# A change to a kernel

A Trainium2 kernel in raw Bass. Each change is traced through the code before it is run; then its result is given, and at the end why.

## The inputs

From the reference program:

~~~python
D_MODEL = 1024
BATCH = 1
SEQ = 512
DEPTH = 1
GRID_W = 64
N_MEM = 256
EPS = 1e-6
Q_BLOCK = 128
NA_HEADS = 8
NA_HEAD_DIM = 64
NA_WIN_R = 8
NA_WIN_C = 16
MLA_HEADS = 8
MLA_NOPE = 64
MLA_ROPE = 32
MLA_V = 64
MLA_Q_RANK = 384
MLA_KV_RANK = 256
ROPE_BASE = 10000.0
MEM_HEADS = 4
MEM_HEAD_DIM = 128
N_EXPERTS = 16
EC_FACTOR = 2
EXPERT_FF = 1024
NA_W = NA_HEADS * NA_HEAD_DIM
MLA_W = MLA_HEADS * MLA_V
MEM_W = MEM_HEADS * MEM_HEAD_DIM
N_BRANCH = 3
IN_SIZES = [NA_W, NA_W, NA_W, MLA_Q_RANK, MLA_KV_RANK, MLA_ROPE, MEM_W, N_BRANCH * D_MODEL]
IN_COLS = int(sum(IN_SIZES))
IN_SPLITS = [int(v) for v in np.cumsum(IN_SIZES)[:-1]]
kernel_name = 'hybrid_na_mla_mem_ec_block'
_drawn_inputs = setup_inputs
def setup_inputs(seed: int = 0) -> dict:
    key = jax.random.key(seed)
    ks = jax.random.split(key, 24)
    L = DEPTH
    nrm = lambda k, shape: jax.random.normal(k, shape, jnp.float32)
    w = lambda k, shape, fan_in: nrm(k, shape) * (fan_in ** -0.5)
    gain = lambda k, shape: 1.0 + 0.05 * nrm(k, shape)
    return {
        'x': nrm(ks[0], (BATCH, SEQ, D_MODEL)),
        'mem': nrm(ks[1], (BATCH, N_MEM, D_MODEL)),
        'g_mix': gain(ks[2], (L, D_MODEL)),
        'w_in': w(ks[3], (L, D_MODEL, IN_COLS), D_MODEL),
        'na_rpb': 0.1 * nrm(ks[4], (L, NA_HEADS, 2 * NA_WIN_R - 1, 2 * NA_WIN_C - 1)),
        'mla_q_norm': gain(ks[5], (L, MLA_Q_RANK)),
        'w_mla_uq': w(ks[6], (L, MLA_Q_RANK, MLA_HEADS * (MLA_NOPE + MLA_ROPE)), MLA_Q_RANK),
        'mla_kv_norm': gain(ks[7], (L, MLA_KV_RANK)),
        'w_mla_ukv': w(ks[8], (L, MLA_KV_RANK, MLA_HEADS * (MLA_NOPE + MLA_V)), MLA_KV_RANK),
        'g_mem': gain(ks[9], (L, D_MODEL)),
        'w_mem_kv': w(ks[10], (L, D_MODEL, 2 * MEM_W), D_MODEL),
        'w_o_na': w(ks[11], (L, NA_W, D_MODEL), NA_W),
        'w_o_mla': w(ks[12], (L, MLA_W, D_MODEL), MLA_W),
        'w_o_mem': w(ks[13], (L, MEM_W, D_MODEL), MEM_W),
        'w_out': w(ks[14], (L, D_MODEL, D_MODEL), D_MODEL),
        'g_ffn': gain(ks[15], (L, D_MODEL)),
        'w_router': w(ks[16], (L, D_MODEL, N_EXPERTS), D_MODEL),
        'b_router': 0.01 * nrm(ks[17], (L, N_EXPERTS)),
        'w_gate': w(ks[18], (L, N_EXPERTS, D_MODEL, EXPERT_FF), D_MODEL),
        'w_up': w(ks[19], (L, N_EXPERTS, D_MODEL, EXPERT_FF), D_MODEL),
        'w_down': w(ks[20], (L, N_EXPERTS, EXPERT_FF, D_MODEL), EXPERT_FF),
        'g_final': gain(ks[21], (D_MODEL,)),
    }
def setup_inputs(seed=0):
    import zlib
    import numpy as np
    out = dict(_drawn_inputs(seed))
    spreads = {}
    factors = {'g_mix': 3.988,
     'na_rpb': 4.811,
     'mla_q_norm': 8.0,
     'mla_kv_norm': 8.0,
     'g_mem': 7.014,
     'b_router': 64.0,
     'g_ffn': 8.0}
    for name, (base, spread) in spreads.items():
        noise = np.random.default_rng([zlib.crc32(name.encode()), seed]).standard_normal(out[name].shape)
        drawn = base * np.exp(spread * noise) if base else spread * noise
        out[name] = __import__('jax').numpy.asarray(drawn.astype(out[name].dtype))
    for name, factor in factors.items():
        out[name] = (out[name] * factor).astype(out[name].dtype)
    return out
~~~

## The kernel

This version passes the check below. Parts that the changes do not touch are left out, as marked.

~~~python
from contextlib import ExitStack
import numpy as np
import concourse.bass as bass
from concourse import mybir
F32 = mybir.dt.float32
F32R = mybir.dt.float32r
U32 = mybir.dt.uint32
ACT = mybir.ActivationFunctionType
ALU = mybir.AluOpType
AX = mybir.AxisListType
P = 128
D = 1024
S = 512
GRID_W = 64
ROWS = S // GRID_W
N_MEM = 256
EPS = 1e-6
NA_HEADS, NA_DIM = 8, 64
WIN_R, WIN_C = 8, 16
MLA_HEADS, NOPE, ROPE, MLA_V = 8, 64, 32, 64
Q_RANK, KV_RANK = 384, 256
ROPE_BASE = 10000.0
MEM_HEADS, MEM_DIM = 4, 128
N_EXP, FF = 16, 1024
CAP = 2 * S // N_EXP
NA_W = NA_HEADS * NA_DIM
MEM_W = MEM_HEADS * MEM_DIM
MLA_QK = NOPE + ROPE
KB = D // P
TB = S // P
MB = N_MEM // P
PAIRS = N_EXP // 2
HALF = D // 2
C_Q, C_K, C_V = 0, NA_W, 2 * NA_W
C_CQ = 3 * NA_W
C_CKV = C_CQ + Q_RANK
C_KR = C_CKV + KV_RANK
C_QM = C_KR + ROPE
C_GATE = C_QM + MEM_W
MASKED = -1.0e30
QUARTERS = 4
NORM_PARTS = 8
LOWEST = -3.0e38
G_MIX, G_MEM, G_Q, G_KV, G_FFN = 0, KB, 2 * KB, 2 * KB + 3, 2 * KB + 5
GAIN_ROWS = 3 * KB + 5
COLS_PER_TILE = P // ROWS
RPB_R, RPB_C = 2 * WIN_R - 1, 2 * WIN_C - 1
TOEP_U = 3 * COLS_PER_TILE
RPB_PITCH, RPB_PAD = 64, 16
RPB_BUF = ROWS * NA_HEADS * ROWS * RPB_PITCH
SLOT_FIRST, SLOT_PREV, SLOT_MID, SLOT_NEXT, SLOT_LAST = range(5)
SLOTS = [(SLOT_FIRST, 0, True, False), (SLOT_PREV, -1, True, False), (SLOT_MID, 0, True, True),
         (SLOT_NEXT, 1, False, True), (SLOT_LAST, 0, False, True)]
def key_tiles(qb):
    return list(range(max(qb - 1, 0), min(qb + 1, TB - 1) + 1))
def table_slots(qb):
    if qb == 0:
        return SLOT_FIRST, SLOT_NEXT - SLOT_FIRST, 2
    if qb == TB - 1:
        return SLOT_PREV, SLOT_LAST - SLOT_PREV, 2
    return SLOT_PREV, 1, 3
def plan():
    jobs, steps = [], []
    def job(src, c0, n, kb):
        jobs.append((src, c0, n, kb))
        return len(jobs) - 1
    def tile(kind, args, j=None):
        steps.append(("tile", kind, args, j, 0))
    def pieces(kind, args, j, n_k, n):
        cuts = list(range(0, n_k, n))
        return ([[("part", kind, args, j, k, k + n)] for k in cuts[:-1]]
                + [[("tile", kind, args, j, cuts[-1])]])
    def weave(phase, numbers, fillers):
        n = 0
        for i, u in enumerate(numbers):
            steps.append(("unit", u, phase))
            end = len(fillers) * (i + 1) // len(numbers)
            for f in fillers[n:end]:
                steps.extend(f)
            n = end
    steps += [("rms", "mem"), ("split", 0, 0, QUARTERS)]
    for kb in range(KB):
        tile("memT", (kb,))
    steps += [("split", 1, 0, QUARTERS), ("rms", "x")]
    for c in range(2):
        j = job("mem_kv", 256 * c, 256, KB)
        for i in range(2):
            tile("kmem", (2 * c + i, i), j)
        steps.append(("end", j))
    for c in range(2):
        j = job("mem_kv", MEM_W + 256 * c, 256, KB)
        for m in range(MB):
            tile("vmem", (m, c), j)
            for kb in range(2):
                tile("nT", (2 * (MB * c + m) + kb,))
        steps.append(("end", j))
    for kind, c0 in (("qna", C_Q), ("kna", C_K)):
        for c in range(2):
            j = job("in", c0 + 256 * c, 256, KB)
            for i in range(2):
                tile(kind, (2 * c + i, i), j)
            steps.append(("end", j))
    for c in range(2):
        j = job("in", C_V + 256 * c, 256, KB)
        for t in range(TB):
            tile("vna", (t, c), j)
        steps.append(("end", j))
    na, mem, mla = (FIRST_UNIT[b] for b in ("na", "mem", "mla"))
    woven = []
    for kind, c0, i0, n in (("cq", C_CQ, 0, 1), ("cq", C_CQ + P, 1, 2), ("qmem", C_QM, 0, 2), ("qmem", C_QM + 256, 2, 2)):
        j = job("in", c0, P * n, KB)
        for i in range(n):
            if (kind, i0 + i) == ("qmem", 1):
                woven.append([("tile", "ssq", ("q",), None, 0)])
                norm_q = len(woven) + 1
            woven += pieces(kind, (i0 + i, i), j, KB, 2)
        woven[-1].append(("end", j))
    for n in range(NORM_PARTS + 3):
        woven[norm_q + n].append(("norm", "q", n))
    weave(0, range(na, mem), woven)
    j = job("in", C_CKV, 256, KB)
    woven = []
    for i in range(2):
        woven += pieces("ckv", (i, i), j, KB, 2)
    woven[-1].append(("end", j))
    woven[2].append(("rope_load",))
    norms = [("norm", "kv", n) for n in range(NORM_PARTS + 2)]
    woven += [[("tile", "ssq", ("kv",), None, 0)], [("latent", 0, 3)] + norms[:2], norms[2:5], norms[5:8], norms[8:]]
    weave(0, range(mem, mla + DRAIN), woven)
    j = job("in", C_KR - NOPE, MLA_QK, KB)
    tile("kpe", (), j)
    steps += [("end", j), ("latent", 3, 5), ("rotate_key",)]
    j = job("uq", 0, 4 * MLA_QK, Q_RANK // P)
    j_kv = job("ukv", 0, 1024, KV_RANK // P)
    for i in range(4):
        tile("uq", (i, i), j)
    steps.append(("end", j))
    j = job("uq", 4 * MLA_QK, 4 * MLA_QK, Q_RANK // P)
    for i in range(3):
        tile("uk", (i,), j_kv)
    for i in range(4):
        tile("uq", (4 + i, i), j)
        tile("uk", (3 + i,), j_kv)
    tile("uk", (7,), j_kv)
    woven = [[("tile", "vmla", (t,), j_kv, 0)] for t in range(TB)]
    woven[-1] += [("end", j_kv), ("end", j)]
    weave(1, range(mla, mla + COPY_LAG), woven)
    weave(1, range(mla + COPY_LAG, len(UNITS) + DRAIN), [])
    for n, (br, wo) in enumerate(((0, "o_na"), (2, "o_mem"), (1, "o_mla"))):
        for half in range(2):
            j = job(wo, 512 * half, 512, 4)
            for i in range(4):
                tile("o", (br, i), j)
            steps.append(("end", j))
            for c in range(2):
                j = job("in", C_GATE + br * D + 512 * half + 256 * c, 256, KB)
                for i in range(2):
                    tile("gate", (n, 4 * half + 2 * c + i, i), j)
                steps.append(("end", j))
    for c in range(4):
        j = job("out", 256 * c, 256, KB)
        for t in range(TB):
            tile("out", (t, c), j)
        steps.append(("end", j))
        for kb in range(2 * c - 4, 2 * c - 2):
            if kb >= 0:
                steps.append(("route", kb))
        for kb in range(2 * c - 2, 2 * c):
            if kb >= 0:
                steps.append(("turn_h", kb))
    for kb in (4, 5):
        steps.append(("route", kb))
    for kb in (6, 7):
        steps.append(("turn_h", kb))
    for kb in (6, 7):
        steps.append(("route", kb))
    ordered, queued = [], []
    for n, st in enumerate(steps):
        if st[0] == "end":
            ordered += queued
            queued = []
            if st[1] + 2 < len(jobs):
                if any(later[0] == "unit" for later in steps[n + 1:n + 6]):
                    queued = [("split", st[1] + 2, q, q + 1) for q in range(QUARTERS)]
                else:
                    ordered.append(("split", st[1] + 2, 0, QUARTERS))
            continue
        if queued and (st[0] == "latent" or st[0] in ("tile", "part") and st[3] == queued[0][1]):
            ordered += queued
            queued = []
        ordered.append(st)
        if queued and st[0] == "unit":
            ordered.append(queued.pop(0))
    steps = ordered
    return jobs, steps
def units_of(branch):
    if branch == "mem":
        return [(branch, g, qb, None) for g in range(2) for qb in range(TB)]
    return [(branch, g, qb, hp) for g in range(4) for qb in range(TB) for hp in range(2)]
UNITS, FIRST_UNIT, GROUPS = [], {}, []
for _br in ("na", "mem", "mla"):
    FIRST_UNIT[_br] = len(UNITS)
    UNITS += units_of(_br)
    _n = 4 if _br == "mem" else 8
    GROUPS += [(_br, g, u, u + _n) for g, u in enumerate(range(FIRST_UNIT[_br], len(UNITS), _n))]
NORM_LAG, TURN_LAG, COPY_LAG, VALUE_LAG, OUT_LAG = 1, 2, 3, 4, 5
DRAIN = OUT_LAG
PHASES = [(0, FIRST_UNIT["mla"]), (FIRST_UNIT["mla"], len(UNITS))]
def unit_at(step, lag=0):
    _, i, phase = step
    first, end = PHASES[phase]
    return i - lag if first <= i - lag < end else None
def group_ending(step, lag):
    u = unit_at(step, lag)
    return next((n for n, g in enumerate(GROUPS) if u is not None and g[3] - 1 == u), None)
def copier(u):
    return int(u % 4 == 3)
def copies_until(u, which):
    return sum(copier(v) == which for v in range(u))
def group_of(u):
    return next(n for n, g in enumerate(GROUPS) if g[2] <= u < g[3])
def width_of(branch, qb):
    return P * len(key_tiles(qb)) if branch == "na" else S
def build(nc, ins, out):
    jobs, steps = plan()
    n_jobs = len(jobs)
    acc_of, part_acc, y_acc, bank_of = {}, {}, {}, {}
    n_acc = 0
    banks = [0, 1, 2]
    open_tile, open_y = None, None
    for n, st in enumerate(steps):
        if st[0] in ("tile", "part"):
            if st[4] == 0:
                open_tile = (banks.pop(0), [])
            open_tile[1].append(n)
            if st[0] == "tile":
                acc_of[n] = n_acc
                part_acc.update((m, n_acc) for m in open_tile[1])
                bank_of[n_acc] = open_tile[0]
                banks.append(open_tile[0])
                n_acc += 1
        elif st[0] == "unit" and unit_at(st, VALUE_LAG) is not None:
            u = unit_at(st, VALUE_LAG)
            br, _, qb, hp = UNITS[u]
            if br == "mem":
                if qb == TB - 1:
                    y_acc[group_of(u)] = n_acc
                    for _ in range(2):
                        bank_of[n_acc] = banks.pop(0)
                        banks.append(bank_of[n_acc])
                        n_acc += 1
            elif hp == 1:
                if qb == 0:
                    open_y = banks.pop(0)
                if qb == TB - 1:
                    y_acc[group_of(u)] = n_acc
                    bank_of[n_acc] = open_y
                    banks.append(open_y)
                    n_acc += 1
    use_of = {a: sum(bank_of[b] == bank_of[a] for b in range(a)) for a in range(n_acc)}
    def uses_until(b, n):
        return sum(bank_of[a] == b for a in range(n))
    acc_at = {}
    for n, st in enumerate(steps):
        if st[0] == "tile":
            acc_at[(st[1],) + st[2]] = acc_of[n]
    job_end = {st[3]: acc_of[n] + 1 for n, st in enumerate(steps) if st[0] == "tile" and st[3] is not None}
    last_gate = max(a for k, a in acc_at.items() if k[0] == "gate")
    n_phase = [y_acc[5] + 2, y_acc[9] + 1]
    with ExitStack() as ctx:
        base = -(-nc.sbuf_base // 64) * 64
        def at(name, shape, off, dt=F32):
            return nc.alloc_sbuf_tensor_at(name, shape, dt, offset=base + off)
        K = 1024
# ... lines 275 to 330 left out
        R = 176 * K
# ... lines 332 to 354 left out
        SM = 206 * K
# ... lines 356 to 366 left out
        bank = [ctx.enter_context(nc.psum_tensor(f"bank{i}", [P, 512], F32)) for i in range(8)]
        ACC, SC, TR = bank[0:3], bank[3:6], bank[6:8]
        rpb_rows = nc.dram_tensor("rpb_rows", (ROWS, NA_HEADS * ROWS, RPB_PITCH), F32, kind="Internal").ap()
        hn_rows = nc.dram_tensor("hn_rows", (S, D), F32, kind="Internal").ap()
        def sem(name):
            return ctx.enter_context(nc.semaphore(name))
        gains_in, rpb_zeroed, rpb_in, toep_in = (sem(x) for x in ("gains_in", "rpb_zeroed", "rpb_in", "toep_in"))
        mem_in = [sem(f"mem_in{m}") for m in range(MB)]
        x_in = [sem(f"x_in{t}") for t in range(TB)]
        rope_in, bias_in, resid_in, route_in = (sem(x) for x in ("rope_in", "bias_in", "resid_in", "route_in"))
        raw_in = [sem(f"raw_in{i}") for i in range(2)]
        w_hi_ready, w_lo_ready = sem("w_hi_ready"), sem("w_lo_ready")
# ... lines 379 to 384 left out
        sq_ready, latent_hi = sem("sq_ready"), sem("latent_hi")
        latent_ready, rope_ready, kpe_spread = sem("latent_ready"), sem("rope_ready"), sem("kpe_spread")
        score_done, max_done, exp_done, p_ready, t_done = (sem(x) for x in ("score_done", "max_done", "exp_done", "p_ready", "t_done"))
        pt_done = [sem("pt_done_act"), sem("pt_done_dve")]
# ... lines 389 to 408 left out
        def job_shape(j):
            return jobs[j][3], jobs[j][2]
        def w_view(t, j):
            kb, n = job_shape(j)
            return t[:, 0:kb * n].rearrange("p (k n) -> p k n", k=kb)
        def wait_read(eng, n):
            for b in range(3):
                if uses_until(b, n) > 0:
                    eng.wait_ge(acc_free[b], uses_until(b, n))
        def wait_tile_read(eng, a):
            eng.wait_ge(acc_free[bank_of[a]], use_of[a] + 1)
        def wait_acc_bank(eng, a):
            if use_of[a] > 0:
                eng.wait_ge(acc_free[bank_of[a]], use_of[a])
        def quarters(j, q, end):
            n = jobs[j][2] * jobs[j][3] // QUARTERS
            return slice(n * q, n * end)
        def y_part(parts, br, g, hp):
            return parts[{"na": 0, "mla": 1, "mem": 2}[br], 2 * g + hp if br == "mem" else g]
        def probs_out(eng, u, which):
            br, _, qb, hp = UNITS[u]
            g = group_of(u)
            eng.wait_ge(t_done, u + 1)
            first = next(v for v in range(GROUPS[g][2], GROUPS[g][3]) if copier(v) == which)
            if u == first and GROUPS[g][:2] == ("mla", 0):
                eng.wait_ge(acc_done, acc_at["vmla", TB - 1] + 1)
            elif u == first and g >= 2:
                eng.wait_ge(acc_done, y_acc[g - 2] + (2 if GROUPS[g - 2][0] == "mem" else 1))
            buf = probs_t[g % 2]
            cols = slice(P * qb, P * qb + P)
            if br == "mem":
                dst = buf[:, :, 0:2, cols]
                src = TR[u % 2][:].rearrange("p (a b n) -> p a b n", a=2, b=2)
            else:
                nk = width_of(br, qb) // P
                dst = buf[:, hp, 0:nk, cols]
                src = TR[u % 2][:, 0:nk * P].rearrange("p (b n) -> p b n", b=nk)
            if which == 0:
                eng.activation(dst, src, ACT.Copy).then_inc(pt_done[0], 1)
            else:
                eng.tensor_copy(dst, src).then_inc(pt_done[1], 1)
        def tok_banks(t):
            return (bank[2], bank[3]) if t % 2 == 0 else (bank[6], bank[7])
        block = ctx.enter_context(nc.Block())
        @block.sync
        def _(sp):
            def load_job(j):
                src, c0, n, kb = jobs[j]
                if j >= 2:
                    sp.wait_ge(w_lo_ready, QUARTERS * (j - 1))
                sp.dma_start(w_view(w_raw[j % 2], j),
                             w_src[src][:, c0:c0 + n].rearrange("(k p) n -> p k n", p=P)).then_inc(raw_in[j % 2], 16)
            for m in range(MB):
                sp.dma_start(mem_tok[:, m, :], ins["mem"][0, P * m:P * m + P, :]).then_inc(mem_in[m], 16)
            load_job(0)
            for row, name, n in ((G_MIX, "g_mix", KB), (G_MEM, "g_mem", KB), (G_Q, "mla_q_norm", 3),
# ... lines 465 to 492 left out
            def load_gate_up(e, i, c):
                src = ins[("w_gate", "w_up")[c // 2]][0, e, (c % 2) * 512:(c % 2 + 1) * 512, :]
                sp.dma_start(gu_w[i][c][:], src.rearrange("(k p) n -> p k n", p=P)).then_inc(gu_in[i][c], 16)
            def load_down(e, c):
                src = ins["w_down"][0, e, c * 512:(c + 1) * 512, :]
                sp.dma_start(down_w[c][:], src.rearrange("(k p) n -> p k n", p=P)).then_inc(down_in[c], 16)
# ... lines 499 to 512 left out
            def next_gate_up(j, i, m):
                sp.wait_ge(chunk_used, 6 * j + (3 * i - 5 + m))
                load_gate_up(2 * j + i, i, 2 * m)
                sp.wait_ge((gate_mm, up_mm)[m], 2 * j + (i - 1))
                load_gate_up(2 * j + i, i, 2 * m + 1)
            def next_down(j, i):
                sp.wait_ge(chunk_used, 6 * j + 3 * i)
                load_down(2 * j + i, 0)
                sp.wait_ge(down_mm, 2 * j + i)
                load_down(2 * j + i, 1)
# ... lines 523 to 543 left out
        def _(pool):
# ... lines 545 to 571 left out
            pool.wait_ge(rope_ready, 1)
            pool.wait_ge(exp_done, FIRST_UNIT["mla"])
            pool.wait_ge(acc_done, n_phase[0])
            for h in range(MLA_HEADS):
# ... lines 576 to 588 left out
        def _(act):
            def split_hi(j, q, end):
                if q == 0:
                    act.wait_ge(raw_in[j % 2], 16 * (j // 2 + 1))
                    if j >= 2:
                        act.wait_ge(acc_done, job_end[j - 2])
                part = quarters(j, q, end)
                act.activation(w_hi[j % 2][:, part], w_raw[j % 2][:, part], ACT.Copy).then_inc(w_hi_ready, end - q)
            def root_table(n):
                act.activation(stat[:, 61 + n:62 + n], eps_col[:], ACT.Sqrt)
            def rms(which):
                tok, loaded, s0, cnt = (mem_tok, mem_in, 0, MB) if which == "mem" else (x_tok, x_in, MB, TB)
                for t in range(cnt):
                    act.wait_ge(loaded[t], 16)
                    if s0 + t > 0:
                        act.wait_ge(sumsq_done, s0 + t)
                    act.activation(junk[:], tok[:, t, :], ACT.Square, accum_out=stat[:, s0 + t:s0 + t + 1]).then_inc(sumsq_done, 1)
                act.wait_ge(sumsq_done, s0 + cnt)
                act.activation(stat[:, 8 + s0:8 + s0 + cnt], stat[:, s0:s0 + cnt], ACT.Sqrt, scale=1.0 / D, bias=eps_col[:]).then_inc(root_done, 1)
            act.wait_ge(const_ready, 2)
            root_table(0)
            act.wait_ge(zeros_ready, 1)
            act.dma_start(rpb_rows.rearrange("a b n -> (a b n)").rearrange("(p n) -> p n", p=P), rpb_zeros[:]).then_inc(rpb_zeroed, 16)
            n_hi = n_copy = n_out = n_gate = 0
            n_units = 0
            for n, st in enumerate(steps):
                if st[0] == "split":
                    split_hi(*st[1:])
                    continue
                if st[0] == "rms":
                    rms(st[1])
                    continue
                if st[0] == "rope_load":
                    act.wait_ge(max_done, FIRST_UNIT["mem"])
                    act.dma_start(rope_cs[NOPE:MLA_QK, 0, :], ins["rope_cos"]).then_inc(rope_in, 16)
                    act.dma_start(rope_cs[NOPE:MLA_QK, 1, :], ins["rope_sin"]).then_inc(rope_in, 16)
                    continue
                if st[0] == "latent":
                    act.wait_ge(latent_ready, 3 if st[1] == 0 else 8)
                    act.wait_ge(acc_done, y_acc[4] + 2 if st[1] == 0 else n_phase[0])
                    for i in range(st[1], st[2]):
                        dst, src = (cq_hi[:, i, :], c_q[:, i, :]) if i < 3 else (ckv_hi[:, i - 3, :], c_kv[:, i - 3, :])
                        act.activation(dst, src, ACT.Copy).then_inc(latent_hi, 1)
                    continue
                if st[0] in ("route", "part", "rotate_key", "norm"):
                    continue
                if st[0] == "turn_h":
                    kb = st[1]
                    act.wait_ge(hnt_ps, kb + 1)
                    if kb >= 2:
                        act.wait_ge(routed, kb - 1)
                    act.activation(hn_t[kb % 2][:], TR[kb % 2][:], ACT.Copy, scale=gain_t[:, G_FFN + kb:G_FFN + kb + 1]).then_inc(hnt_ready, 1)
                    continue
                if st[0] == "unit":
                    u = unit_at(st, COPY_LAG)
                    if u is not None and copier(u) == 0:
                        probs_out(act, u, 0)
                    u = unit_at(st)
                    if u is not None:
                        br, _, qb, _ = UNITS[u]
                        act.wait_ge(max_done, u + 1)
                        if u >= 3:
                            act.wait_ge(t_done, u - 2)
                        w = width_of(br, qb)
                        src = probs[u % 3] if br == "na" else SC[u % 3]
                        if br == "mem":
                            for hp in range(2):
                                part = slice(256 * hp, 256 * hp + 256)
# ... lines 657 to 663 left out
                    if g is not None:
                        br = GROUPS[g][0]
                        for hp in range(2 if br == "mem" else 1):
                            a = y_acc[g] + hp
                            act.wait_ge(acc_done, a + 1)
# ... lines 669 to 705 left out
                elif kind == "vna":
                    t, c = args
                    act.wait_ge(table_ready, 1)
                    act.activation(v_na[:, t, 256 * c:256 * c + 256], ps[:, 0:256], ACT.Copy).then_inc(acc_free[bank_of[a]], 1)
                elif kind == "qmem":
                    act.activation(q_mem[:, args[0], :], ps[:], ACT.Copy, scale=MEM_DIM ** -0.5).then_inc(acc_free[bank_of[a]], 1)
                elif kind in ("cq", "ckv"):
                    i = args[0]
                    if kind == "ckv":
                        act.wait_ge(acc_done, acc_at["ssq", "q"] + 1)
                    act.activation(square[i][:], ps[:], ACT.Square).then_inc(sq_ready, 1)
                    dst = c_q if kind == "cq" else c_kv
                    act.activation(dst[:, i, :], ps[:], ACT.Copy).then_inc(acc_free[bank_of[a]], 1)
                elif kind == "ssq":
                    width = Q_RANK if args[0] == "q" else KV_RANK
                    if args[0] == "kv":
                        act.wait_ge(latent_ready, 3)
                    act.activation(rms_root[:], ps[:], ACT.Sqrt, scale=1.0 / width, bias=eps_col[:]).then_inc(acc_free[bank_of[a]], 1)
                elif kind == "kpe":
                    act.activation(k_pe[NOPE:MLA_QK, :], ps[NOPE:MLA_QK, :], ACT.Copy, scale=MLA_QK ** -0.5).then_inc(acc_free[bank_of[a]], 1)
                elif kind == "uq":
# ... lines 727 to 772 left out
        def _(pe):
# ... lines 774 to 776 left out
            def passes(n_k, ps, lhs, rhs, k0=0, end=None):
                for k in range(k0, n_k if end is None else end):
                    (l_hi, l_lo), (r_hi, r_lo) = lhs(k), rhs(k)
                    pe.matmul(ps, l_hi, r_hi, start=(k == 0), stop=False)
                    pe.matmul(ps, l_hi, r_lo, start=False, stop=False)
                    last = pe.matmul(ps, l_lo, r_hi, start=False, stop=(k == n_k - 1))
                if end is None:
                    last.then_inc(acc_done, 1)
            def scores(u):
# ... lines 786 to 788 left out
                rows = slice(P * qb, P * qb + P)
                if br == "na":
                    kts = key_tiles(qb)
                    part = slice(NA_DIM * hp, NA_DIM * hp + NA_DIM)
                    pe.matmul(SC[u % 3][:, 0:P * len(kts)], q_na[part, g, rows], k_na[part, g, P * kts[0]:P * (kts[-1] + 1)],
                              start=True, stop=True).then_inc(score_done, 1)
                elif br == "mem":
                    for h in range(2):
                        last = pe.matmul(SC[u % 3][:, 256 * h:256 * h + 256], q_mem[:, 2 * g + h, rows], k_mem[:, 2 * g + h, :],
# ... lines 798 to 802 left out
            def turn(u):
                pe.wait_ge(p_ready, u + 1)
                if u >= 2:
                    pe.wait_ge(pt_done[copier(u - 2)], copies_until(u - 1, copier(u - 2)))
                for j in range(width_of(UNITS[u][0], UNITS[u][2]) // P):
                    last = pe.transpose(TR[u % 2][:, P * j:P * j + P], probs[u % 3][:, P * j:P * j + P], ident[:])
                last.then_inc(t_done, 1)
            def values(u):
                br, g, qb, hp = UNITS[u]
                n = group_of(u)
                if br == "mem" and qb < TB - 1 or hp == 0:
                    return
                for which in range(2):
                    pe.wait_ge(pt_done[which], copies_until(u + 1, which))
                buf = probs_t[n % 2]
                a = y_acc[n]
                if br == "mem":
                    for hp in range(2):
                        wait_acc_bank(pe, a + hp)
# ... lines 822 to 828 left out
                ps = ACC[bank_of[a]]
                v = v_na if br == "na" else v_mla
                kts = key_tiles(qb) if br == "na" else range(TB)
                cols = slice(P * qb, P * qb + P)
                for j, kt in enumerate(kts):
                    for hp in range(2):
                        c0 = P * g + 64 * hp
                        last = pe.matmul(ps[64 * hp:64 * hp + 64, cols], v[:, kt, c0:c0 + 64], buf[:, hp, j, cols],
                                         start=(j == 0), stop=(j == len(kts) - 1))
                if qb == TB - 1:
                    last.then_inc(acc_done, 1)
            for n, st in enumerate(steps):
                if st[0] in ("split", "rms", "latent", "rotate_key", "norm", "rope_load"):
                    continue
                if st[0] == "turn_h":
# ... lines 844 to 857 left out
                if st[0] == "unit":
                    u = unit_at(st)
                    if u is not None:
                        if u == FIRST_UNIT["na"]:
                            wait_read(pe, acc_at["vna", TB - 1, 1] + 1)
                            pe.wait_ge(table_ready, 1)
                        if u == FIRST_UNIT["mem"]:
                            wait_tile_read(pe, acc_at["qmem", 1, 1])
                        if u == FIRST_UNIT["mem"] + TB:
                            wait_tile_read(pe, acc_at["qmem", 3, 1])
                        if u == FIRST_UNIT["mla"]:
                            pe.wait_ge(kpe_spread, MLA_HEADS)
                        if u >= FIRST_UNIT["mla"] and u == GROUPS[group_of(u)][2]:
                            h = 2 * UNITS[u][1] + 1
                            wait_read(pe, max(acc_at["uq", h, h % 4], acc_at["uk", h]) + 1)
# ... lines 873 to 886 left out
                if j is not None:
                    pe.wait_ge(w_lo_ready, QUARTERS * (j + 1))
                    wh, wl = w_view(w_hi[j % 2], j), w_view(w_lo[j % 2], j)
                def w_cols(c0, c):
                    return lambda k: (wh[:, k, c0:c0 + c], wl[:, k, c0:c0 + c])
                if kind in ("memT", "nT"):
                    kb, = args
# ... lines 894 to 897 left out
                    last.then_inc(acc_done, 1)
                    continue
                if kind == "ssq":
                    cnt = 3 if args[0] == "q" else 2
                    pe.wait_ge(sq_ready, 3 if args[0] == "q" else 5)
                    for i in range(cnt):
                        last = pe.matmul(ps[:], ones[:], square[i][:], start=(i == 0), stop=(i == cnt - 1))
                    last.then_inc(acc_done, 1)
                    continue
                nt = lambda k: (nt_hi[:, k, :], nt_lo[:, k, :])
                if (kind, args) == ("kmem", (0, 0)):
                    wait_read(pe, acc_at["memT", KB - 1] + 1)
                if (kind, args) == ("qna", (0, 0)):
                    wait_read(pe, acc_at["nT", KB - 1] + 1)
                if kind == "kmem":
                    passes(KB, ps[:, 0:N_MEM], w_cols(P * args[1], P), lambda k: (memt_hi[:, k, :], memt_lo[:, k, :]))
                elif kind == "vmem":
                    m = args[0]
                    passes(KB, ps[:, 0:256], lambda k: (memt_hi[:, k, P * m:P * m + P], memt_lo[:, k, P * m:P * m + P]), w_cols(0, 256))
                elif kind in ("qna", "kna", "cq", "ckv", "qmem"):
                    passes(KB, ps[:], w_cols(P * args[1], P), nt, k0, end)
                elif kind == "gate":
                    passes(KB, ps[:], w_cols(P * args[2], P), nt)
                elif kind == "kpe":
                    passes(KB, ps[0:MLA_QK, :], w_cols(0, MLA_QK), nt, k0, end)
                elif kind == "vna":
                    t = args[0]
                    passes(KB, ps[:, 0:256], lambda k: (nt_hi[:, k, P * t:P * t + P], nt_lo[:, k, P * t:P * t + P]), w_cols(0, 256))
                elif kind == "uq":
                    pe.wait_ge(latent_ready, 6)
                    passes(3, ps[0:MLA_QK, :], w_cols(MLA_QK * args[1], MLA_QK), lambda k: (cq_hi[:, k, :], cq_lo[:, k, :]))
                elif kind == "uk":
                    pe.wait_ge(latent_ready, 10)
                    passes(2, ps[0:NOPE, :], w_cols((NOPE + MLA_V) * args[0], NOPE), lambda k: (ckv_hi[:, k, :], ckv_lo[:, k, :]))
                elif kind == "vmla":
                    t = args[0]
                    vh = wh.rearrange("p k (h c) -> p k h c", h=MLA_HEADS)[:, :, :, NOPE:NOPE + MLA_V]
                    vl = wl.rearrange("p k (h c) -> p k h c", h=MLA_HEADS)[:, :, :, NOPE:NOPE + MLA_V]
                    passes(2, ps[:], lambda k: (ckv_hi[:, k, P * t:P * t + P], ckv_lo[:, k, P * t:P * t + P]),
                           lambda k: (vh[:, k], vl[:, k]))
                elif kind == "o":
                    br, i = args
                    passes(4, ps[:], w_cols(P * i, P), lambda k: (y_hi[br, k][:], y_lo[br, k][:]))
                elif kind == "out":
                    t = args[0]
                    if args == (0, 0):
                        for k in range(KB):
                            pe.wait_ge(merged_lo, k + 1)
                            passes(KB, ps[:, 0:256], lambda k: (m_hi[:, k, 0:P], m_lo[:, k, 0:P]), w_cols(0, 256), k,
                                   k + 1 if k < KB - 1 else None)
                        continue
                    passes(KB, ps[:, 0:256], lambda k: (m_hi[:, k, P * t:P * t + P], m_lo[:, k, P * t:P * t + P]), w_cols(0, 256))
            wait_read(pe, n_acc)
            pe.wait_ge(logit_ready, 1)
            for t in range(TB):
                last = pe.transpose(bank[1][:, N_EXP * t:N_EXP * t + N_EXP], logit_t[:, P * t:P * t + P], ident[0:N_EXP, 0:N_EXP])
            last.then_inc(logit_tok, 1)
            pe.wait_ge(aff_ready, 1)
            for t in range(TB):
# ... lines 957 to 961 left out
            def turn_rows():
                for kb in range(KB):
                    last = pe.transpose(bank[6 + kb // 4][:, P * (kb % 4):P * (kb % 4) + P], xs_cur[:, P * kb:P * kb + P], ident[:])
                last.then_inc(xs_tr, 1)
            def send(e, tiles):
                for t in tiles:
                    if t == 0:
                        pe.wait_ge(y_ready, e + 1)
                    if t >= 2:
                        pe.wait_ge(summed, 2 * TB * e + 2 * (t - 1))
                    for hf in range(2):
                        rows = slice(CAP * hf, CAP * hf + CAP)
                        for part, y in enumerate((ye_hi, ye_lo)):
                            last = pe.matmul(tok_banks(t)[hf][:], one_hot[rows, P * t:P * t + P], y[rows, :],
                                             start=(part == 0), stop=(part == 1))
                    last.then_inc(comb_ps, 1)
# ... lines 978 to 1024 left out
        def _(dve):
            chain = [0]
            def link(ins_):
                chain[0] += 1
                ins_.then_inc(dve_seq, 1)
                dve.wait_ge(dve_seq, chain[0])
            def split_lo(j, q, end):
                dve.wait_ge(w_hi_ready, QUARTERS * j + end)
                part = quarters(j, q, end)
                dve.tensor_tensor(w_lo[j % 2][:, part], w_raw[j % 2][:, part],
                                  w_hi[j % 2][:, part].bitcast(F32), ALU.subtract).then_inc(w_lo_ready, end - q)
            def inverse(r):
                link(dve.reciprocal(r, r))
            dve.wait_ge(gain_ps, 1)
            dve.tensor_copy(gain_t[:, 0:GAIN_ROWS], TR[0][:, 0:GAIN_ROWS]).then_inc(gain_ready, 1)
            dve.wait_ge(gain_ready, 1)
            def scale_rows(which):
                tok, s0, cnt = (mem_tok, 0, MB) if which == "mem" else (x_tok, MB, TB)
                dve.wait_ge(root_done, 1 if which == "mem" else 2)
                inverse(stat[:, 8 + s0:8 + s0 + cnt])
                for t in range(cnt):
                    dve.tensor_scalar(tok[:, t, :], tok[:, t, :], stat[:, 8 + s0 + t:9 + s0 + t], None, ALU.mult).then_inc(xn_ready, 1)
            n_hi = n_gate = 0
            def minus_hi(dst, ps, hi):
                return dve.tensor_tensor(dst, ps, hi.bitcast(F32), ALU.subtract)
            def norm(which, n):
                a = acc_at["ssq", which]
                dve.wait_ge(acc_free[bank_of[a]], use_of[a] + 1)
                if n < NORM_PARTS:
                    w = S // NORM_PARTS
                    cols = slice(w * n, w * n + w)
                    link(dve.reciprocal(rms_root[:, cols], rms_root[:, cols]))
                    return
                c, g0 = (c_q, G_Q) if which == "q" else (c_kv, G_KV)
                i = n - NORM_PARTS
                dve.scalar_tensor_tensor(c[:, i, :], c[:, i, :], gain_t[:, g0 + i:g0 + i + 1], rms_root[:],
                                         ALU.mult, ALU.mult).then_inc(latent_ready, 1)
            def rotate(dst, src, cos, sin):
                swap = [16 * (q // 16) + (q % 16 + 8) % 16 for q in range(32)]
                rows = slice(NOPE, MLA_QK)
                link(dve.stream_shuffle(rope_b[rows, :], src, swap))
                link(dve.tensor_tensor(rope_b[rows, :], rope_b[rows, :], sin, ALU.mult))
                link(dve.tensor_tensor(rope_a[rows, :], src, cos, ALU.mult))
                return dve.tensor_tensor(dst, rope_a[rows, :], rope_b[rows, :], ALU.add)
            for n, st in enumerate(steps):
                if st[0] in ("route", "turn_h", "part", "rope_load"):
                    continue
                if st[0] == "split":
                    split_lo(*st[1:])
                    continue
                if st[0] == "rms":
                    scale_rows(st[1])
                    continue
                if st[0] == "latent":
                    for i in range(st[1], st[2]):
                        dve.wait_ge(latent_hi, i + 1)
                        dst, hi, src = ((cq_lo, cq_hi, c_q), (ckv_lo, ckv_hi, c_kv))[i // 3]
                        k = i % 3
                        dve.tensor_tensor(dst[:, k, :], src[:, k, :], hi[:, k, :].bitcast(F32), ALU.subtract).then_inc(latent_ready, 1)
                    continue
                if st[0] == "norm":
                    norm(*st[1:])
                    continue
                if st[0] == "rotate_key":
                    dve.wait_ge(rope_in, 32)
                    dve.wait_ge(acc_free[bank_of[acc_at["kpe",]]], use_of[acc_at["kpe",]] + 1)
                    rotate(k_pe[NOPE:MLA_QK, :], k_pe[NOPE:MLA_QK, :], rope_cs[NOPE:MLA_QK, 0, :], rope_cs[NOPE:MLA_QK, 1, :]).then_inc(rope_ready, 1)
                    dve.wait_ge(rope_ready, 1)
                    continue
                if st[0] == "unit":
                    u = unit_at(st, COPY_LAG)
                    if u is not None and copier(u) == 1:
                        probs_out(dve, u, 1)
                    u = unit_at(st)
                    if u is not None:
                        br, g, qb, hp = UNITS[u]
                        dve.wait_ge(score_done, u + 1)
                        m = soft_m[:, u % 4, :]
                        if br == "na":
                            if u >= 3:
                                dve.wait_ge(t_done, u - 2)
                            s0, ds, ns = table_slots(qb)
                            w = P * ns
                            bias = table[:, 2 * g + hp, s0:s0 + ds * (ns - 1) + 1:ds, :]
                            link(dve.tensor_tensor(probs[u % 3][:, 0:w].rearrange("p (a b) -> p a b", a=ns),
                                                   SC[u % 3][:, 0:w].rearrange("p (a b) -> p a b", a=ns), bias, ALU.add))
                            dve.tensor_reduce(m[:, 0:1], probs[u % 3][:, 0:w], AX.X, ALU.max, negate=True).then_inc(max_done, 1)
                        elif br == "mem":
                            dve.tensor_reduce(m, SC[u % 3][:].rearrange("p (a b) -> p a b", a=2), AX.X, ALU.max, negate=True).then_inc(max_done, 1)
                        else:
                            dve.tensor_reduce(m[:, 0:1], SC[u % 3][:], AX.X, ALU.max, negate=True).then_inc(max_done, 1)
                    u = unit_at(st, NORM_LAG)
                    if u is not None:
                        br, _, qb, _ = UNITS[u]
                        dve.wait_ge(exp_done, u + 1)
                        nh = 2 if br == "mem" else 1
                        link(dve.reciprocal(soft_r[:, u % 4, 0:nh], soft_s[:, u % 4, 0:nh]))
                        for hp in range(nh):
                            part = slice(256 * hp, 256 * hp + 256) if nh == 2 else slice(0, width_of(br, qb))
                            last = dve.tensor_scalar(probs[u % 3][:, part], probs[u % 3][:, part], soft_r[:, u % 4, hp:hp + 1], None, ALU.mult)
                        last.then_inc(p_ready, 1)
                    g = group_ending(st, OUT_LAG)
                    if g is not None:
                        br = GROUPS[g][0]
                        for hp in range(2 if br == "mem" else 1):
                            a = y_acc[g] + hp
                            n_hi += 1
                            dve.wait_ge(hi_done, n_hi)
                            minus_hi(y_part(y_lo, br, GROUPS[g][1], hp)[:], ACC[bank_of[a]][:], y_part(y_hi, br, GROUPS[g][1], hp)[:]).then_inc(acc_free[bank_of[a]], 1)
                    continue
                kind, args = st[1], st[2]
                a = acc_of[n]
                ps = ACC[bank_of[a]]
                if kind in ("memT", "nT"):
                    kb, = args
                    n_hi += 1
                    dve.wait_ge(hi_done, n_hi)
                    if kind == "memT":
                        dst, src, hi, g0 = memt_lo[:, kb, :], ps[:, 0:N_MEM], memt_hi[:, kb, :], G_MEM
                    else:
                        dst, src, hi, g0 = nt_lo[:, kb, :], ps[:], nt_hi[:, kb, :], G_MIX
                    dve.scalar_tensor_tensor(dst, src, gain_t[:, g0 + kb:g0 + kb + 1], hi.bitcast(F32),
                                             ALU.mult, ALU.subtract).then_inc(acc_free[bank_of[a]], 1)
                elif kind == "uq":
                    n_hi += 1
                    dve.wait_ge(hi_done, n_hi)
                    rotate(q_mla[NOPE:MLA_QK, args[0], :], ps[NOPE:MLA_QK, :], rope_cs[NOPE:MLA_QK, 0, :],
                           rope_cs[NOPE:MLA_QK, 1, :]).then_inc(acc_free[bank_of[a]], 1)
                    dve.wait_ge(acc_free[bank_of[a]], use_of[a] + 1)
                elif kind == "gate":
                    br_n, d, _ = args
                    i = n_gate % 4
                    dve.wait_ge(acc_free[bank_of[a]], use_of[a] + 1)
                    if br_n == 0:
                        dve.tensor_tensor(merged[:, d, :], branch_o[i][:], gate_s[n_gate % 2][:], ALU.mult).then_inc(gate_used, 1)
                    else:
                        link(dve.tensor_tensor(branch_o[i][:], branch_o[i][:], gate_s[n_gate % 2][:], ALU.mult))
                        dve.tensor_tensor(merged[:, d, :], merged[:, d, :], branch_o[i][:], ALU.add).then_inc(gate_used, 1)
                    n_gate += 1
                    dve.wait_ge(gate_used, n_gate)
                    if br_n == 2:
                        dve.wait_ge(merged_hi, d + 1)
                        dve.tensor_tensor(m_lo[:, d, :], merged[:, d, :], m_hi[:, d, :].bitcast(F32), ALU.subtract).then_inc(merged_lo, 1)
                elif kind == "out":
                    t, c = args
                    dve.wait_ge(acc_done, a + 1)
                    dve.wait_ge(resid_in, 16 * TB)
                    cols = slice(256 * c, 256 * c + 256)
                    dve.tensor_tensor(h_tok[:, t, cols], ps[:, 0:256], h_tok[:, t, cols], ALU.add).then_inc(acc_free[bank_of[a]], 1)
            dve.wait_ge(hsq_done, 4 * TB)
            dve.tensor_reduce(stat[:, 16:16 + TB], h_part[:], AX.X, ALU.add).then_inc(hsum_ready, 1)
            dve.wait_ge(hroot_done, 1)
            inverse(stat[:, 20:20 + TB])
            for t in range(TB):
# ... lines 1179 to 1209 left out
            def gained_rows():
                for b in range(2):
                    g4 = gain_t[:, G_FFN + 4 * b:G_FFN + 4 * b + 4].unsqueeze(2).broadcast_to([P, 4, P])
                    last = dve.tensor_tensor(xs_t[:, 4 * b:4 * b + 4, :], bank[6 + b][:].rearrange("p (k n) -> p k n", k=4), g4, ALU.mult)
                last.then_inc(xs_t_ready, 1)
            def add_rows(e):
                for t in range(TB):
                    dve.wait_ge(comb_ps, TB * e + (t + 1))
                    for hf in range(2):
                        cols = slice(HALF * hf, HALF * hf + HALF)
                        dve.tensor_tensor(h_tok[:, t, cols], tok_banks(t)[hf][:], h_tok[:, t, cols], ALU.add).then_inc(summed, 1)
# ... lines 1221 to 1250 left out
INPUTS = ["x", "mem", "g_mix", "w_in", "na_rpb", "mla_q_norm", "w_mla_uq", "mla_kv_norm", "w_mla_ukv", "g_mem",
# ... lines 1252 to 1266 left out
def kernel(**inputs):
# ... lines 1268 to 1273 left out
    for name, a in given.items():
        arrays[f"in_{name}"] = a
        aps[name] = nc.dram_tensor(f"in_{name}", a.shape, mybir.dt.from_np(a.dtype), kind="ExternalInput").ap()
    out = nc.dram_tensor("out", (1, S, D), F32, kind="ExternalOutput").ap()
# ... lines 1278 to 1280 left out
~~~

## The check

Each version is built for the chip and then run in the instruction-level simulator with its race detector on. The run must end, and the outputs must be finite and agree with the reference within bounds. A version can fail by a data race, a semaphore race, a deadlock, NaN or inf, wrong values, a read of memory that it has not written, or a refusal by the build. The simulator fills memory that was never written with NaN and refuses most reads of bytes that still belong to an earlier tile.

## Change 1, to the kernel above

~~~diff
--- before.py
+++ after.py
@@ -106,34 +106,39 @@
             tile("vna", (t, c), j)
         steps.append(("end", j))
     na, mem, mla = (FIRST_UNIT[b] for b in ("na", "mem", "mla"))
-    woven = []
-    for kind, c0, i0, n in (("cq", C_CQ, 0, 1), ("cq", C_CQ + P, 1, 2), ("qmem", C_QM, 0, 2), ("qmem", C_QM + 256, 2, 2)):
+    woven, norms = [], {}
+    for kind, c0, i0, n in (("cq", C_CQ, 0, 1), ("cq", C_CQ + P, 1, 2), ("ckv", C_CKV, 0, 2), ("qmem", C_QM, 0, 2)):
         j = job("in", c0, P * n, KB)
         for i in range(n):
-            if (kind, i0 + i) == ("qmem", 1):
-                woven.append([("tile", "ssq", ("q",), None, 0)])
-                norm_q = len(woven) + 1
+            if (kind, i) in (("ckv", 1), ("qmem", 1)):
+                which = "q" if kind == "ckv" else "kv"
+                woven.append([("tile", "ssq", (which,), None, 0)])
+                norms[which] = len(woven) + 1
             woven += pieces(kind, (i0 + i, i), j, KB, 2)
         woven[-1].append(("end", j))
     for n in range(NORM_PARTS + 3):
-        woven[norm_q + n].append(("norm", "q", n))
-    weave(0, range(na, mem), woven)
-    j = job("in", C_CKV, 256, KB)
+        woven[norms["q"] + n].append(("norm", "q", n))
+    weave(0, range(na, mem - 2), woven)
+    j = job("in", C_QM + 256, 256, KB)
     woven = []
     for i in range(2):
-        woven += pieces("ckv", (i, i), j, KB, 2)
+        woven += pieces("qmem", (2 + i, i), j, KB, 2)
     woven[-1].append(("end", j))
-    woven[2].append(("rope_load",))
-    norms = [("norm", "kv", n) for n in range(NORM_PARTS + 2)]
-    woven += [[("tile", "ssq", ("kv",), None, 0)], [("latent", 0, 3)] + norms[:2], norms[2:5], norms[5:8], norms[8:]]
-    weave(0, range(mem, mla + DRAIN), woven)
+    weave(0, range(mem - 2, mem + TB), woven)
+    norms = [[("norm", "kv", n)] for n in range(NORM_PARTS + 2)]
+    weave(0, range(mem + TB, mla), [[("rope_load",)] + norms[0] + norms[1]] + [a + b + c for a, b, c in zip(norms[2::3], norms[3::3], norms[4::3])])
     j = job("in", C_KR - NOPE, MLA_QK, KB)
-    tile("kpe", (), j)
-    steps += [("end", j), ("latent", 3, 5), ("rotate_key",)]
+    woven = pieces("kpe", (), j, KB, 2) + [[]]
+    woven[2].append(("latent", 0, 3))
+    woven[3].append(("end", j))
+    weave(0, range(mla, mla + DRAIN), woven)
+    steps.append(("latent", 3, 5))
     j = job("uq", 0, 4 * MLA_QK, Q_RANK // P)
     j_kv = job("ukv", 0, 1024, KV_RANK // P)
     for i in range(4):
         tile("uq", (i, i), j)
+        if i == 0:
+            steps.append(("rotate_key",))
     steps.append(("end", j))
     j = job("uq", 4 * MLA_QK, 4 * MLA_QK, Q_RANK // P)
     for i in range(3):
@@ -624,7 +629,7 @@
                     act.dma_start(rope_cs[NOPE:MLA_QK, 1, :], ins["rope_sin"]).then_inc(rope_in, 16)
                     continue
                 if st[0] == "latent":
-                    act.wait_ge(latent_ready, 3 if st[1] == 0 else 8)
+                    act.wait_ge(latent_ready, 5)
                     act.wait_ge(acc_done, y_acc[4] + 2 if st[1] == 0 else n_phase[0])
                     for i in range(st[1], st[2]):
                         dst, src = (cq_hi[:, i, :], c_q[:, i, :]) if i < 3 else (ckv_hi[:, i - 3, :], c_kv[:, i - 3, :])
@@ -924,7 +929,7 @@
                     t = args[0]
                     passes(KB, ps[:, 0:256], lambda k: (nt_hi[:, k, P * t:P * t + P], nt_lo[:, k, P * t:P * t + P]), w_cols(0, 256))
                 elif kind == "uq":
-                    pe.wait_ge(latent_ready, 6)
+                    pe.wait_ge(latent_ready, 8)
                     passes(3, ps[0:MLA_QK, :], w_cols(MLA_QK * args[1], MLA_QK), lambda k: (cq_hi[:, k, :], cq_lo[:, k, :]))
                 elif kind == "uk":
                     pe.wait_ge(latent_ready, 10)
@@ -1086,7 +1091,6 @@
                     norm(*st[1:])
                     continue
                 if st[0] == "rotate_key":
-                    dve.wait_ge(rope_in, 32)
                     dve.wait_ge(acc_free[bank_of[acc_at["kpe",]]], use_of[acc_at["kpe",]] + 1)
                     rotate(k_pe[NOPE:MLA_QK, :], k_pe[NOPE:MLA_QK, :], rope_cs[NOPE:MLA_QK, 0, :], rope_cs[NOPE:MLA_QK, 1, :]).then_inc(rope_ready, 1)
                     dve.wait_ge(rope_ready, 1)
@@ -1146,6 +1150,8 @@
                     dve.scalar_tensor_tensor(dst, src, gain_t[:, g0 + kb:g0 + kb + 1], hi.bitcast(F32),
                                              ALU.mult, ALU.subtract).then_inc(acc_free[bank_of[a]], 1)
                 elif kind == "uq":
+                    if args[0] == 0:
+                        dve.wait_ge(rope_in, 32)
                     n_hi += 1
                     dve.wait_ge(hi_done, n_hi)
                     rotate(q_mla[NOPE:MLA_QK, args[0], :], ps[NOPE:MLA_QK, :], rope_cs[NOPE:MLA_QK, 0, :],
~~~

### Trace

1. Hunks in order.
 - `plan()` weave, first part: the job `("ckv", C_CKV, 0, 2)` moves into the neighbourhood phase, and `ssq` for "q" and "kv" are placed before `ckv` 1 and `qmem` 1. It touches ACC banks 0-2, `square`, `rms_root`, `c_kv`.
 - The weave range shrinks to `range(na, mem - 2)`. Qmem 2-3 go to `range(mem - 2, mem + TB)`. The kv norms go to `range(mem + TB, mla)` through a `zip`.
 - `kpe` is cut into pieces and woven into the drain. `latent 0,3` sits there, and `rotate_key` comes after `uq` 0.
 - ACT `latent`: both waits on `latent_ready` become 5.
 - PE `uq`: `latent_ready` 6 becomes 8.
 - DVE: the `rope_in` wait moves from `rotate_key` to `uq` 0.

2. Filler positions in the first weave. `pieces(..., KB, 2)` has cuts 0, 2, 4, 6, so three parts and one tile: four fillers. The list is `cq` 0 at 0-3, `cq` 1 at 4-7, `cq` 2 at 8-11, `ckv` 0 at 12-15, `ssq q` at 16, `ckv` 1 at 17-20, `qmem` 0 at 21-24, `ssq kv` at 25, `qmem` 1 at 26-29. That is 30 fillers. Units: na has 4·4·2 = 32, so `mem` = 32 and `range(0, 30)` has 30 numbers; `30 * (i + 1) // 30` = i + 1. Filler i follows unit i exactly.

3. `norms["q"] = len(woven) + 1` is taken with 17 entries in the list, so 18. `woven[norms["q"] + n].append(("norm", "q", n))` for n = 0..10 puts the reciprocals (n 0-7) at 18-25 and the three `latent_ready` products (n 8, 9, 10) at 26, 27, 28. All indices are below 30.

4. Does ACT hang at `ckv` 0? Its tile, after unit 15, does `act.wait_ge(acc_done, acc_at["ssq", "q"] + 1)`, while PE runs `ssq q` after unit 16. PE at unit 16 turns unit 14: `p_ready` 15 comes from DVE at step 15 with exp of unit 14, done by ACT at step 14. The copy of unit 12 (`copier` 0, ACT) falls at step 15, before the tile. `values(12)` has hp 0 and, as printed, returns. The lines of `scores` are partly left out; the SC slot is that of unit 13, whose max and exp are both behind ACT's position. `sq_ready` 3 is set by the `cq` tiles. The one-unit lead fits within the lags, so this wait is met as far as the printed lines show.

5. Is the ACC bank for `ssq q` free then? With queue [a, b, c]: `cq` 0 takes a, `cq` 1 b, y opens c at step 5; `cq` 2 takes a; y closes at step 11, giving [b, c, a]. `ckv` 0 takes b, y opens c at step 13, and `ssq q` takes a, last used by `cq` 2, which ACT freed after unit 11. No wait on blocked work here.

6. The same question for `ssq kv`, after unit 25. Bank: `ckv` 1 takes b and closes at 20; y takes a at step 21, `qmem` 0 takes c, `ssq kv` takes b, freed by ACT at 20. PE's `sq_ready` 5 is met by `ckv` 1. PE completes the tile.

7. ACT's side of `ssq kv`: `if args[0] == "kv": act.wait_ge(latent_ready, 3)`, which protects `rms_root` from being overwritten before the q products have read it. Who supplies the three counts? Only `norm q` n = 8, 9, 10 on DVE, after units 26, 27 and 28 (step 3). ACT stands after unit 25 and walks `steps` in order, so its unit 26 work is behind this wait.

8. Follow DVE. At step 26: `score_done` 27 needs PE scores, then the lagged unit 25 needs `dve.wait_ge(exp_done, u + 1)` = 26, the exponential of unit 25, already done by ACT. Supposing everything else at this step is available, filler 26 runs `norm q` 8 and `latent_ready` becomes 1. At step 27 the lagged unit is 26, so DVE waits for `exp_done` ≥ 27. That increment comes from ACT's unit 26 step, which is blocked on `latent_ready` ≥ 3. DVE cannot reach fillers 27 and 28. ACT waits for DVE and DVE for ACT.

9. Can another increment break the cycle? `latent_ready` is also raised by kv norms and by the `latent` split, both much later in DVE's step list. The regrouping at the end of `plan()` moves only `split` entries. ACT's `exp_done` is one per unit, as `pool.wait_ge(exp_done, FIRST_UNIT["mla"])` confirms. The cycle is independent of timing.

10. Kv norms. `norms` has 10 one-entry lists. After entries 0 and 1, `zip(norms[2::3], norms[3::3], norms[4::3])` has lengths 3 (2, 5, 8), 3 (3, 6, 9) and 2 (4, 7). It stops after two triples, so `norm kv` 8 and 9 are never issued. These are the two products of `c_kv`.

11. Consequence of step 10: before any `latent` step, `latent_ready` could reach only 3 (q's products). ACT at `("latent", 0, 3)` waits for 5, and the DVE split waits for `latent_hi` from ACT. This is a second permanent hang, had execution come so far.

12. Remaining hunks. With the intended 5 products, `uq` at 8 means 5 + 3 and `uk` at 10 means 5 + 5, which agree. `rope_in` 32 is waited at `uq` 0, which precedes `rotate_key` on DVE. `kpe` passes already take `k0, end`; its pieces are 4 and `woven[3]` is the tile, which `end` follows. The `rope_load` wait on `max_done` 32 is met by the time of unit 36. The placement of `c_kv` in SBUF is left out, so an overlap with na buffers cannot be judged.

13. Forecast: two deadlocks, both certain on every schedule. The first met is ACT at `ssq kv` after unit 25 against DVE at unit 27's `exp_done` wait; the dropped norms would hang the later `latent` step. The run is expected not to end.

Verdict before the run: it deadlocks (chance of passing: 2 in 100).

### Result

The version deadlocked.

~~~text
DeadlockException: Deadlock detected!
simulate(): machine quiescent with 9 timeline(s) still parked — deadlock:
  Core 0: DVE waits for ACT, ACT waits for DVE.
  The program has branches, so an instruction said to be still to come may never run.
  Core 0: DVE is stuck at I-6024 (Reciprocal, kernel.py:1125): exp_done (Sem141) is 26 and must be >= 27. ACT I-862 (Activation, kernel.py:666) would add 1, but comes 3 instructions after I-859, where ACT is stuck; 45 more instructions would add to it.
  Core 0: ACT is stuck at I-859 (Activation, kernel.py:728): latent_ready (Sem136) is 1 and must be >= 3. DVE I-6028 (TensorScalarPtr, kernel.py:1065) would add 1, but comes 2 instructions after I-6024, where DVE is stuck; 6 more instructions would add to it.
  Core 0: PE is stuck at I-2721 (EventSemaphore, just before kernel.py:813): p_ready (Sem142) is 26 and must be >= 27. DVE I-6026 (TensorScalarPtr, kernel.py:1128) would add 1, but comes 1 instruction after I-6024, where DVE is stuck; 45 more instructions would add to it.
  Core 0: SP is stuck at I-249 (DMACopy, kernel.py:464): w_lo_ready (Sem117) is 60 and must be >= 64. DVE I-6064 (TensorTensor, kernel.py:1039) would add 1, but comes 22 instructions after I-6024, where DVE is stuck; 40 more instructions would add to it.
  Core 0: PL is stuck at I-488 (EventSemaphore, just before kernel.py:5
~~~

## Trying a fix

Steps 7 and 8: ACT waits for `latent_ready` 3 and has 1, DVE for `exp_done` 27 and has 26. The q products must precede filler 26. Step 10 names the hidden second fault: `zip` drops kv norms 8 and 9.

~~~diff
--- before.py
+++ after.py
@@ -118,5 +118,5 @@
         woven[-1].append(("end", j))
     for n in range(NORM_PARTS + 3):
-        woven[norms["q"] + n].append(("norm", "q", n))
+        woven[norms["q"] + 2 * n // 3].append(("norm", "q", n))
     weave(0, range(na, mem - 2), woven)
     j = job("in", C_QM + 256, 256, KB)
@@ -127,5 +127,5 @@
     weave(0, range(mem - 2, mem + TB), woven)
     norms = [[("norm", "kv", n)] for n in range(NORM_PARTS + 2)]
-    weave(0, range(mem + TB, mla), [[("rope_load",)] + norms[0] + norms[1]] + [a + b + c for a, b, c in zip(norms[2::3], norms[3::3], norms[4::3])])
+    weave(0, range(mem + TB, mla), [[("rope_load",)] + norms[0] + norms[1]] + [sum(norms[k:k + 3], []) for k in range(2, NORM_PARTS + 2, 3)])
     j = job("in", C_KR - NOPE, MLA_QK, KB)
     woven = pieces("kpe", (), j, KB, 2) + [[]]
~~~

Norms q 0 to 10 now fall in fillers 18 to 24, so `latent_ready` 3 needs only exponentials that ACT issued before `ssq kv`. Kv norms fill units 36 to 39 as 2, 3, 3 and 2, giving 5 before `latent`. Bank order is unchanged. The left-out SBUF placement of `c_kv` and `k_pe`, both written earlier than in the passing version, remains the risk; no count looks short. Chance of passing: 84 in 100.

The patched version passed the check.

The run confirms that both hunks together let the program end with agreeing values; it was not run on a chip. The patch cures both hangs, adds no semaphore wait and keeps the whole change. No run tested either hunk alone. "The q products must precede filler 26" is too strict: filler 26 itself would still serve, since DVE needs `exp_done` 27 only at unit 27, and the message shows that product issued.

## Why change 1 failed

ACT, PE and DVE each walk `steps` in list order, so an increment listed later cannot serve a wait when its own engine first needs something that the waiting engine lists after that wait. Before the change, `ssq kv` stood in a later weave than all q norms. For the `zip`, the shortest slice sets the length. A chip would hang too; the Trainium skill's page on debugging hangs lists unsatisfiable semaphore waits as a cause.

The trace in hindsight. Steps 7 and 8 decided the reported hang and hold. Steps 4 to 6 rightly found no hang before it, since ACT did reach the `ssq kv` wait. Step 4 rested in part on the omitted lines of `scores`, and step 12 left the placement of `c_kv` open; the run of the patched version reports no fault there in the simulator.

The second fault of steps 10 and 11 recounts correctly, but the failing run stopped before it, so no run showed that hang. The patched version issues norms 8 and 9, as its last slice, from k = 8, holds both.

To carry over. When a tile with a cross-engine wait is moved earlier in a shared step list, place its producers by filler number and check that every one comes before the first point where the producing engine needs, directly or through another engine, anything that the waiting engine lists after that wait. When a list is regrouped with `zip`, count the entries of each slice.
